# A change to a kernel

A Trainium2 kernel in raw Bass. Each change is traced through the code before it is run; then its result is given, and at the end why.

## The inputs

From the reference program:

~~~python
D_MODEL = 1024
BATCH = 1
SEQ = 256
DEPTH = 1
HEAD_DIM = 64
N_SWA_HEADS = 8
N_SWA_KV = 2
WINDOW = 128
BLOCK = 128
N_DSA_HEADS = 4
N_IDX_HEADS = 4
IDX_DIM = 64
TOPK_MAX = 256
N_MEM_HEADS = 4
MEM_LEN = 256
N_BRANCH = 3
D_FF = 4 * D_MODEL
ROPE_THETA = 10000.0
EPS = 1e-6
SWA_WIDTH = N_SWA_HEADS * HEAD_DIM
SWA_KV_WIDTH = N_SWA_KV * HEAD_DIM
DSA_WIDTH = N_DSA_HEADS * HEAD_DIM
MEM_WIDTH = N_MEM_HEADS * HEAD_DIM
IN_SPLITS = (SWA_WIDTH, SWA_KV_WIDTH, SWA_KV_WIDTH,
             DSA_WIDTH, HEAD_DIM, HEAD_DIM,
             N_IDX_HEADS * IDX_DIM, IDX_DIM, N_IDX_HEADS,
             MEM_WIDTH, N_BRANCH * D_MODEL)
D_IN = sum(IN_SPLITS)
DEPTH_2 = 2
N_A_LAYERS = DEPTH_2 // 2
N_B_LAYERS = DEPTH_2 - N_A_LAYERS
DN_ALPHA = (2.0 * DEPTH_2) ** 0.25
DN_BETA = (8.0 * DEPTH_2) ** -0.25
LN_EPS = 1e-5
FFN_DIM = int(math.ceil(8 * D_MODEL / 3 / 256)) * 256
SGU_HIDDEN = 4 * D_MODEL
SGU_HALF = SGU_HIDDEN // 2
SGU_GROUPS = 8
SGU_CHUNK = 128
N_HEADS = 16
def setup_inputs(seed=0):
    out = dict(first_inputs(seed))
    for name, value in second_inputs(seed + 1).items():
        if name != "x":
            out[name + "_2"] = value
    return out
def setup_inputs(seed=0):
    import zlib
    import numpy as np
    out = dict(_drawn_inputs(seed))
    spreads = {}
    factors = {'g_mix': 3.291,
     'b_gate': 8.0,
     'sinks': 23.624,
     'g_mem': 8.0,
     'g_mlp': 3.131,
     'g_final': 2.758,
     'rel_table_2': 4.062,
     'sgu_ln_g_2': 8.0,
     'sgu_ln_b_2': 51.02,
     'sgu_b_s_2': 4.737,
     'cmp_b1_2': 22.891}
    for name, (base, spread) in spreads.items():
        noise = np.random.default_rng([zlib.crc32(name.encode()), seed]).standard_normal(out[name].shape)
        drawn = base * np.exp(spread * noise) if base else spread * noise
        out[name] = jnp.asarray(drawn.astype(out[name].dtype))
    for name, factor in factors.items():
        out[name] = (out[name] * factor).astype(out[name].dtype)
    return out
~~~

## The kernel

This version passes the check below. Parts that the changes do not touch are left out, as marked.

~~~python
from contextlib import ExitStack
import numpy as np
import concourse.bass as bass
from concourse import mybir
F32 = mybir.dt.float32
I32 = mybir.dt.int32
BF16 = mybir.dt.bfloat16
F32R = mybir.dt.float32r
ACT = mybir.ActivationFunctionType
ALU = mybir.AluOpType
AX = mybir.AxisListType
P = 128
S = 256
NB = S // P
D = 1024
KT = D // P
HD = 64
UNIT = 2048
UC = UNIT // KT
SLOTS = 3
SPLIT = 3
AHEAD = SLOTS - 1
# ... lines 23 to 25 left out
BODY = 6
# ... lines 27 to 37 left out
MLP_CHUNKS = 4 * D // UC
FFN = 2816
FFN_CHUNKS = FFN // UC
# ... lines 41 to 46 left out
NH, NG = 16, 4
# ... lines 48 to 50 left out
N_FFN = 4
MLP_BODY, FFN_BODY = 3, 2
V_GMIX, V_GMEM, V_GMLP, V_GFIN, V_LNG, V_LNB, V_BG, N_VEC = 0, 1, 2, 3, 4, 10, 16, 19
V_B1, V_PE, N_COLV = KT * N_VEC, KT * N_VEC + 4, KT * N_VEC + 4 + 32
K_ID, K_SWA, K_CAUSAL, K_FREQ, K_ROW, N_CONST = 0, 128, 384, 640, 672, 673
KV_ORDER = (3, 5, 0, 1, 2, 4)
TOK = {0: 3, 1: 5, 3: 8}
def plan_units():
    u = [("proj", i) for i in range(N_PROJ)] + [("memkv", i) for i in range(2)]
    u += [("gate", i) for i in range(12)]
    u += [("pswa", 0), ("pswa", 1), ("pdm", 0), ("pdm", 1)]
    u += [("wout", i) for i in range(4)]
    u += [("mu", 0)]
    for c in range(1, MLP_CHUNKS):
        u += [("mu", c), ("md", c - 1)]
    u += [("md", MLP_CHUNKS - 1)]
    def ffn(f):
        out = [("w1", f, 0), ("w3", f, 0)]
        for c in range(1, FFN_CHUNKS):
            out += [("w1", f, c), ("w3", f, c), ("w2", f, c - 1)]
        return out + [("w2", f, FFN_CHUNKS - 1)]
# ... lines 72 to 80 stand in the diff
N_PAIR = NH // 2
MIX1 = [("I", 0), ("I", 1), ("I", 2), ("G", 1, 0), ("I", 3), ("S", 0, 0), ("S", 0, 1), ("G", 1, 1),
        ("S", 0, 2), ("S", 0, 3), ("S", 1, 0), ("G", 2, 0), ("S", 1, 1), ("S", 1, 2), ("S", 1, 3), ("G", 2, 1),
        ("G", 3, 0), ("T", 0), ("G", 3, 1), ("G", 4, 0), ("V", 0), ("S", 2, 0), ("S", 2, 1), ("S", 2, 2),
        ("G", 4, 1), ("T", 1), ("S", 2, 3), ("G", 5, 0), ("G", 5, 1), ("V", 1), ("S", 3, 0), ("S", 3, 1),
        ("S", 3, 2), ("G", 6, 0), ("G", 6, 1), ("T", 2), ("S", 3, 3), ("G", 7, 0), ("G", 7, 1), ("V", 2),
        ("G", 8, 0), ("G", 8, 1), ("T", 3), ("G", 9, 0), ("G", 9, 1), ("V", 3), ("G", 10, 0), ("G", 10, 1),
# ... lines 88 to 94 left out
def plan_tiles():
# ... lines 96 to 100 left out
    def ffn(f):
        out = [("f", f, c, t) for c in range(FFN_CHUNKS) for t in range(2)]
        return out[0:2] + [("ht", f)] + out[2:] if f in TOK else out
# ... lines 104 to 118 left out
    names += [("m", 0), ("hm", 0), ("m", 1), ("hm", 1), ("rel",)] + [("m", c) for c in range(2, MLP_CHUNKS)]
    names += norm(3) + ffn(0) + [("wst", i) for i in range(2)]
    names += half_norm(4, 0) + [("sv", 0, 0)] + half_norm(4, 1) + [("sv", 1, 0), ("sv", 0, 1), ("sv", 1, 1)]
    names += [("sv", i, b) for i in range(2, 8) for b in range(NB)]
    names += [("su", i) for i in range(16)] + [("mix", i) for i in range(16)]
    names += norm(5) + ffn(1)
# ... lines 125 to 131 stand in the diff
    names += [("qg",)] + [("q", i) for i in range(4)] + [("qt",), ("q", 4), ("cs", 0), ("q", 5)] + probs(0)
    names += [("q", 6), ("ct", 0), ("ov", 0), ("q", 7), ("cs", 1)]
    for i in range(1, N_PAIR):
        names += probs(i) + [("ov", i)]
        if i == 2:
            names += [("ct", 1)]
    names += norm(8) + ffn(3) + norm(9)
    held, out, turn = [0] * 8, {}, 0
    for seq, name in enumerate(names):
        if name[0] == "m":
            bank = name[1] % MLP_BODY
        elif name[0:2] == ("n", 2):
            bank = 2 + name[3]
        elif name[0] == "hm":
# ... lines 146 to 151 stand in the diff
            bank = 7
        else:
            bank, turn = turn % 4, turn + 1
        out[name] = (bank, held[bank], seq)
# ... lines 156 to 163 stand in the diff
EXTRA = SPLIT
LAST = {("wout", 3), ("md", MLP_CHUNKS - 1), ("so", 7), ("wo", 3)} | {("w2", f, FFN_CHUNKS - 1) for f in range(N_FFN)}
SECOND = {("w3", 0, 0), ("sv", 1), ("w3", 1, 0), ("kv", 5), ("q", 0), ("w3", 3, 0)}
BY_POOL = SECOND | {("pdm", 1)}
def plan_split_slots():
    slots, turn = [], 0
    for name in ORDER:
        if name not in SPLITS:
# ... lines 172 to 194 left out
def split_free(name):
    q = SPLITS[name]
    held = [n for n in ORDER if n in SPLITS and SPLITS[n] < q and split_slot(SPLITS[n]) == split_slot(q)]
# ... lines 198 to 200 left out
def arrival(u):
    held = [ORDER[j][0] for j in range(u % SLOTS, u + 1, SLOTS)]
    return 16 * (len(held) + held.count("pdm"))
TILES = plan_tiles()
# ... lines 205 to 223 left out
def two_blocks(nc, t, out):
    ctx = ExitStack()
    with ctx:
# ... lines 227 to 233 left out
        def sem(name):
            return ctx.enter_context(nc.semaphore(name))
# ... lines 236 to 240 left out
        ring = sb("ring", [P, SLOTS, UNIT])
# ... lines 242 to 254 left out
        hid_tok = hid[:, 2, :].rearrange("p (b c) -> p b c", b=NB)
# ... lines 256 to 258 left out
        two = sb("two", [P, 2, KT, S], F32R)
# ... lines 260 to 305 left out
        at = [0]
# ... lines 307 to 312 left out
        at = [NH // 2 * S]
        pc = take(at, NB, NH, 32, of=shared_rows)
        pcT = take(at, NG, S, of=shared_rows)
        at = [2 * KT * S]
# ... lines 317 to 320 left out
        at = [2 * KT * S]
# ... lines 322 to 334 left out
        at = [0]
# ... lines 336 to 342 left out
        at = [0]
        qT = take(at, 8, S)
        prob_late = take(at, 8, S)
        k_cmp = take(at, 2, 2, 2, S)
        k_att = take(at, 2, 2, 2, S)
        vv = take(at, 2 * NB, NG, HD)
        cx_all = take(at, 2 * 16 * NG * 16)
        cx = cx_all.rearrange("p (s j g i) -> p s j g i", s=2, j=16, g=NG)
        prob = [cx_all.rearrange("p (k s) -> p k s", k=8), k_cmp.rearrange("p a b c s -> p (a b c) s"), prob_late,
# ... lines 352 to 357 stand in the diff
        nsa_g = take(at, NB, 3 * NH)
        nsa_gT = take(at, S)[0:3 * NH, :]
        rel_dram = nc.dram_tensor("rel_scratch", (NH, P, N_REL), F32, kind="Internal")
        ident = const[:, K_ID:K_ID + P]
        mask_swa = const[:, K_SWA:K_SWA + S]
        mask_causal = const[:, K_CAUSAL:K_CAUSAL + S]
        freq = const[:, K_FREQ:K_FREQ + 32]
        row_valid = const[:, K_ROW:K_ROW + 1]
        arrived = [sem(f"arrived{i}") for i in range(SLOTS)]
        half_done = sem("half_done")
        unit_used = sem("unit_used")
        hi_ready = sem("hi_ready")
        split_ready = sem("split_ready")
        hT_rounded, hT_ready = sem("hT_rounded"), sem("hT_ready")
        tile_done = sem("tile_done")
        tile_read = [sem(f"tile_read{i}") for i in range(8)]
        x_in = [sem(f"x_in{b}") for b in range(NB)]
        mem_in, ident_in, const_in, vec_in, rel_in, sink_ld, pos_in = (
            sem(n) for n in ("mem_in", "ident_in", "const_in", "vec_in", "rel_in", "sink_ld", "pos_in"))
        fills = sem("fills")
# ... lines 378 to 383 stand in the diff
        var_ready, sd_ready, xn_ready = sem("var_ready"), sem("sd_ready"), sem("xn_ready")
        ht_rounded = sem("ht_rounded")
        angle_ready, trig_ready = sem("angle_ready"), sem("trig_ready")
        roped_ready = sem("roped_ready")
        score_done = sem("score_done")
        score_read = [sem(f"score_read{i}") for i in range(3)]
        neg_ready, exp_ready, prob_ready = sem("neg_ready"), sem("exp_ready"), sem("prob_ready")
        pv_done, o_read = sem("pv_done"), sem("o_read")
        merged_ready = sem("merged_ready")
        gated_parts = sem("gated_parts")
        act_ready, hid_rounded, hid_ready = sem("act_ready"), sem("hid_rounded"), sem("hid_ready")
        ws_ready, sgu_var, sgu_sd, v_ready = sem("ws_ready"), sem("sgu_var"), sem("sgu_sd"), sem("v_ready")
        k_swapped = [sem(f"k_swapped{i}") for i in range(4)]
        cx_ready = sem("cx_ready")
        hidc_ready = sem("hidc_ready")
        cscore_ready, cexp_ready, pc_ready = sem("cscore_ready"), sem("cexp_ready"), sem("pc_ready")
        o_rounded = sem("o_rounded")
        scored, score_taken, exps_ready = sem("scored"), sem("score_taken"), sem("exps_ready")
        probs_ready = sem("probs_ready")
        attended_rounded, attended_ready = sem("attended_rounded"), sem("attended_ready")
        merged_raw, merged_rounded = sem("merged_raw"), sem("merged_rounded")
        stored = sem("stored")
        dve_step, act_step, pool_step = sem("dve_step"), sem("act_step"), sem("pool_step")
        def bank_of(name):
            return banks[TILES[name][0]]
        def tile_ready(eng, name):
            eng.wait_ge(tile_done, TILES[name][2] + 1)
            return bank_of(name)
        def tile_copied(eng, name):
            eng.wait_ge(tile_read[TILES[name][0]], TILES[name][1] + 1)
        def frees(name):
# ... lines 415 to 422 stand in the diff
                return [r.rearrange("p k s -> p (k s)")[:, 0:n] for r in both_two]
            at = split_shift(q)
            return [split[:, place, part, at:at + n] for part in range(2)]
        def parts(name, k):
            return [r.rearrange("p (k c) -> p k c", k=k) for r in halves(SPLITS[name], width(name))]
        def chained(eng, step):
            count = [0]
            def link(ins):
                ins.then_inc(step, 1)
                count[0] += 1
                eng.wait_ge(step, count[0])
# ... lines 434 to 436 left out
        def attention(n):
            tiles = []
            if n < 2:
                for h in range(8):
                    kv, j = h // 4, h % 4
                    part = slice(64 * kv, 64 * kv + 64)
# ... lines 443 to 447 left out
            else:
                for b in range(NB):
                    for h in (0, 2, 1, 3):
                        part = slice(64 * (h % 2), 64 * (h % 2) + 64)
# ... lines 452 to 481 left out
        def _(sp):
            for b in range(NB):
                sp.dma_start(resid[:, b, :], t["x"][0, b * P:(b + 1) * P, :]).then_inc(x_in[b], 16)
# ... lines 485 to 489 left out
            w1 = [t["ffn_w1_2"][f // 2, f % 2].rearrange("(k p) c -> p k c", p=P) for f in range(N_FFN)]
            w3 = [t["ffn_w3_2"][f // 2, f % 2].rearrange("(k p) c -> p k c", p=P) for f in range(N_FFN)]
            w2 = [t["ffn_w2_2"][f // 2, f % 2].rearrange("(r k p) c -> r p k c", p=P, k=2) for f in range(N_FFN)]
            mu = t["w_mlp_in"][0].rearrange("(k p) c -> p k c", p=P)
            md = t["w_mlp_out"][0].rearrange("(r k p) c -> r p k c", p=P, k=2)
            def source(name):
                kind, i = name[0], name[-1]
                return {
# ... lines 498 to 502 left out
                    "mu": lambda: up(t["w_mlp_in"][0], i * UC),
                    "md": lambda: down(t["w_mlp_out"][0], i),
                    "w1": lambda: w1[name[1]][:, :, i * UC:(i + 1) * UC],
                    "w3": lambda: w3[name[1]][:, :, i * UC:(i + 1) * UC],
                    "w2": lambda: w2[name[1]][i],
                    "sv": lambda: up(t["sgu_w_in_2"][0], SGU + i * UC),
# ... lines 509 to 515 stand in the diff
                }[kind]()
# ... lines 517 to 527 stand in the diff
                                     w.rearrange("(k p) c -> p k c", p=P)[:, :, name[1] * 512:(name[1] + 1) * 512]
                                     ).then_inc(arrived[u % SLOTS], 16)
                    return
                src = source(name)
# ... lines 532 to 540 stand in the diff
                        s = (u + k) % SLOTS
                        view = src(i)
                        dst = ring[:, s, :].rearrange("p (k c) -> p k c", k=view.shape[1])
                        split = sp.snap(i * BODY + (AHEAD + q + k - SLOTS + 1))
                        sp.wait_ge(split_ready, split)
                        sp.dma_start(dst, view).then_inc(arrived[s], 16)
            def column(w, c):
# ... lines 548 to 565 stand in the diff
                    load((kind, i))
            load(("proj", 0))
            sp.wait_ge(vec_in, 16 * 9)
            sp.dma_start(const[:, P:N_CONST], t["consts"][:, P:N_CONST]).then_inc(const_in, 16)
            load(("proj", 1))
            sp.dma_start(memt, t["mem"][0].rearrange("(b p) d -> p b d", p=P)).then_inc(mem_in, 16)
            for i in range(2, N_PROJ):
                load(("proj", i))
            some("memkv", 2)
            some("gate", 12)
            some("pswa", 2)
            some("pdm", 2)
            some("wout", 4)
            load(("mu", 0))
            body = []
            for k in range(MLP_BODY):
                body += [column(mu, (MLP_BODY, k + 1)), rows(md, (MLP_BODY, k))]
            load_loop(("mu", 1), (MLP_CHUNKS - 1) // MLP_BODY, body)
            load(("md", MLP_CHUNKS - 1))
            ffn(0)
            some("sv", 8)
# ... lines 587 to 595 stand in the diff
            some("wo", 4)
            ffn(3)
            for b in range(NB):
                for h in range(2):
                    sp.wait_ge(xn_ready, 4 * 9 + 2 * b + h + 1)
                    sp.dma_start(out[0, b * P:(b + 1) * P, h * 512:(h + 1) * 512],
                                 resid[:, b, h * 512:(h + 1) * 512]).then_inc(stored, 16)
            sp.wait_ge(stored, 16 * 4)
        @block.tensor
        def _(pe):
            owed = [0]
            def mm(o, lhsT, rhs, start, stop):
                ins = pe.matmul(o, lhsT, rhs, start=start, stop=stop)
                return ins
            def settle(ins):
                if owed[0]:
                    ins.then_inc(unit_used, owed[0])
                    owed[0] = 0
            def open_tile(name):
                b, held, _ = TILES[name]
                if held:
                    pe.wait_ge(tile_read[b], held)
                return banks[b]
            def have(name):
                if name in SPLITS:
                    pe.wait_ge(split_ready, AHEAD + SPLITS[name] + 1)
                else:
                    u = UNITS[name]
                    pe.wait_ge(arrived[u % SLOTS], arrival(u))
# ... lines 625 to 664 left out
            def down_split(unit, act):
                for b in range(NB):
                    ins = down_half(unit, act, b)
                ins.then_inc(unit_used, 1)
            def down_last(before, last, n):
# ... lines 670 to 685 left out
                add(0, 1, 1).then_inc(unit_used, 1)
# ... lines 687 to 689 left out
                add(1, 1, 1).then_inc(unit_used, 1)
# ... lines 691 to 792 left out
            def index_scores(h):
                o = open_pair(("I", h))
                part = slice(64 * (h % 2), 64 * (h % 2) + 64)
# ... lines 796 to 801 left out
            def score_pair(n, p):
                tiles = attention(n)
# ... lines 804 to 810 left out
            def turn_probs(n, p):
                tiles = attention(n)
# ... lines 813 to 820 left out
            def values(n, p):
                tiles = attention(n)
# ... lines 823 to 825 left out
                for a in range(2):
                    _, _, w, _, _, _, v, part, col = tiles[2 * p + a]
# ... lines 828 to 869 left out
            def split_in_turn(first, k, i, tiles):
                q = SPLITS[first] + k
                pe.wait_ge(split_ready, i * BODY + (AHEAD + q + 1))
                return [r.rearrange("p (k c) -> p k c", k=tiles) for r in halves(q + BODY, UNIT)]
            def mlp(n):
# ... lines 875 to 909 left out
                def chunk_in_turn(k, i):
                    b, held, _ = TILES[("m", MLP_BODY + k + 1)]
                    pe.wait_ge(tile_read[b], i + (held - 1))
# ... lines 913 to 920 left out
                turns = (MLP_CHUNKS - 1) // MLP_BODY
# ... lines 922 to 942 left out
            def ffn(f, between=None):
# ... lines 944 to 947 left out
                def up_w3(tiles, w3):
                    for ft in range(2):
                        up_T_split(tiles[ft][:, S:2 * S], w3, ft * P, P).then_inc(tile_done, 1)
                    owed[0] += 1
                def first_by_features():
                    have(("w1", f, 0))
                    tiles = [open_tile(("f", f, 0, ft)) for ft in range(2)]
                    up_w1(tiles, parts(("w1", f, 0), KT))
# ... lines 956 to 959 left out
                def first_by_tokens(n):
# ... lines 961 to 964 left out
                    up_tok_split(o[:, S:2 * S], parts(("w3", f, 0), KT), UC, 0, turns=n).then_inc(tile_done, 1)
# ... lines 966 to 970 left out
                def turn_hidden():
# ... lines 972 to 974 left out
                    for ft in range(2):
                        for b in range(NB):
                            ins = turn(o[:, ft * S + b * P:ft * S + (b + 1) * P], hid_tok[:, b, ft * P:(ft + 1) * P])
                            settle(ins)
# ... lines 979 to 983 left out
                if f in TOK:
                    clear_acc()
                done = MLP_CHUNKS + f * FFN_CHUNKS + (8 if f else 0)
                def chunk(c):
                    have(("w1", f, c + 1))
                    tiles = [open_tile(("f", f, c + 1, ft)) for ft in range(2)]
# ... lines 990 to 995 stand in the diff
                        for m in range(2):
                            tile_copied(pe, ("ch", 1, m))
                        clear_acc()
                    have(("w2", f, c))
                    pe.wait_ge(hid_ready, done + c + 1)
                    return parts(("w2", f, c), 2), hidden_chunk(c % FFN_BODY)
                def chunk_in_turn(k, i):
                    tiles = []
                    w1 = split_in_turn(("w1", f, 1), 3 * k, i, KT)
                    for ft in range(2):
                        b, held, _ = TILES[("f", f, FFN_BODY + k + 1, ft)]
                        pe.wait_ge(tile_read[b], i + (held - 1))
                        tiles.append(banks[b])
                    up_w1(tiles, w1)
                    up_w3(tiles, split_in_turn(("w1", f, 1), 3 * k + 1, i, KT))
                    w2 = split_in_turn(("w1", f, 1), 3 * k + 2, i, 2)
                    pe.wait_ge(hid_ready, i * FFN_BODY + (done + k + 1))
                    return w2, hidden_chunk(k)
                turns = (FFN_CHUNKS - 1) // FFN_BODY
# ... lines 1015 to 1024 left out
                def last():
                    have(("w2", f, FFN_CHUNKS - 1))
                    pe.wait_ge(hid_ready, done + FFN_CHUNKS)
# ... lines 1028 to 1037 left out
            def first_two(units, tiles, n):
                for j in range(2):
                    have(units[j])
                    o = open_tile(tiles[j][0])
                    up_tok_split(o[:, 0:S], parts(units[j], KT), S, 0, None if j else n,
                                 turns=n if j else None).then_inc(tile_done, 1)
# ... lines 1044 to 1078 left out
            def gated_unit(i):
                have(("so", i))
                pe.wait_ge(hid_ready, MLP_CHUNKS + FFN_CHUNKS + i + 1)
# ... lines 1082 to 1085 left out
                    mix(ft)
            down_last(gated_unit(6), lambda: gated_unit(7), 5)
            ffn(1)
            first_two([("kv", s) for s in (3, 5)], [[("kv", s, b) for b in range(NB)] for s in (3, 5)], 6)
            for s in KV_ORDER[2:]:
                have(("kv", s))
                tiles = [open_tile(("kT", s, f)) for f in range(2)]
# ... lines 1093 to 1118 stand in the diff
            o = open_tile(("ck",))
            for half in range(2):
                for m in range(2):
                    ins = mm(o[half * 64:half * 64 + 64, 0:P], cw2[:, 0, m, :],
                             hidc[:, 0, m].rearrange("p g i -> p (g i)"), m == 0, m == 1)
                    settle(ins)
            ins.then_inc(tile_done, 1)
            for m in range(2):
                tile_copied(pe, ("ch", 1, m))
            o = open_tile(("cv",))
# ... lines 1129 to 1136 left out
            o = open_tile(("qg",))
            up_T_split(o[0:3 * NH, 0:S], parts(("qg", 0), KT), 0, 3 * NH, 7).then_inc(tile_done, 1)
# ... lines 1139 to 1145 left out
                tile_copied(pe, ("qg",))
# ... lines 1147 to 1151 left out
            def pair_scores(i):
                tile_copied(pe, ("q", i))
                for b in range(NB):
                    for br in range(2):
                        for hh in range(2):
                            p = 2 * b + hh
                            h, g, _, part, w = pair_tile(i, p)
# ... lines 1159 to 1256 left out
            down_half(unit, rows, 1).then_inc(unit_used, 1)
# ... lines 1258 to 1261 left out
        def _(act):
# ... lines 1263 to 1272 left out
            def round_unit(name, i=None, offset=0):
# ... lines 1274 to 1276 left out
                act.wait_ge(arrived[u % SLOTS], (0 if i is None else i * (16 * BODY // SLOTS)) + arrival(u))
                if i is not None or free:
                    act.wait_ge(unit_used, free)
                if name == ("wout", 3):
                    act.wait_ge(unit_used, UNITS[("pdm", 1)] + 1)
                elif name == ("so", 7):
                    act.wait_ge(hid_ready, MLP_CHUNKS + FFN_CHUNKS + 8)
                act.activation(halves(q if i is None else q + BODY, n)[0], ring[:, u % SLOTS, 0:n],
                               ACT.Copy).then_inc(hi_ready, 1)
            def round_next(name, k):
                round_unit(ORDER[UNITS[name] + k])
# ... lines 1288 to 1292 left out
            def gain(n, b, h):
# ... lines 1294 to 1303 left out
                ins.then_inc(frees(name), 1)
            def round_half(n, b, h):
                hi = both_two[0] if n == 1 else hT_hi
                tile_copied(act, ("n", n, b, h))
                act.activation(hi[:, 4 * h:4 * h + 4, b * P:(b + 1) * P], hT_tmp[:, 4 * h:4 * h + 4, b * P:(b + 1) * P],
                               ACT.Copy).then_inc(hT_rounded, 1)
# ... lines 1310 to 1321 left out
            def round_turned(n, b):
                for h in range(2):
                    o = tile_ready(act, ("n", n, b, h))
                    act.activation(hT_hi[:, 4 * h:4 * h + 4, b * P:(b + 1) * P],
                                   o[:, :].rearrange("p (k s) -> p k s", k=4), ACT.Copy).then_inc(hT_rounded, 1)
# ... lines 1327 to 1336 left out
            def copy_tile(name, dst, cols=S, scale=None):
# ... lines 1338 to 1342 left out
                ins.then_inc(frees(name), 1)
# ... lines 1344 to 1371 left out
            def gate(i, f):
# ... lines 1373 to 1375 left out
                act.activation(gate_tile(f), o[:, 0:S], ACT.Tanh, scale=0.5,
                               bias=colv[:, row:row + 1]).then_inc(frees(("g", f)), 1)
# ... lines 1378 to 1392 left out
            def copy_probs(n):
                tiles = attention(n)
                for p in range(4):
# ... lines 1396 to 1401 left out
                    act.activation(dst, src, ACT.Copy).then_inc(frees(("T", n, p)), 1)
            def copy_out(n):
                act.wait_ge(pv_done, 4 * n + 4)
                dst, src = out_place(n, 0)
                act.activation(dst, src, ACT.Copy).then_inc(o_rounded, 1)
# ... lines 1407 to 1420 left out
            for ft in range(KT):
                act.wait_ge(merged_raw, ft + 1)
                act.activation(hT_hi[:, ft, :], gate_tile(ft), ACT.Copy, scale=0.5).then_inc(merged_rounded, 1)
# ... lines 1424 to 1430 left out
            def mlp():
                first = ("mu", 1)
                seq = TILES[("m", 2)][2] + 1 - 2
                turns = (MLP_CHUNKS - 1) // MLP_BODY
                def relu(c):
                    bank, _, seq = TILES[("m", c)]
                    activate(bank, seq + 1, ACT.Relu, 2 * S)
                def round_hidden(c):
                    o = tile_ready(act, ("hm", c))
                    act.activation(hid_hi[:, c].rearrange("p f s -> p (f s)"), o[:, :], ACT.Copy).then_inc(ht_rounded, 1)
# ... lines 1441 to 1462 left out
            def ffn(f, following, between=None):
                first = ("w1", f, 1)
                def silu(c, ft):
                    bank, _, seq = TILES[("f", f, c, ft)]
                    activate(bank, seq + 1, ACT.Silu, S)
                def silu_in_turn(k, ft, i):
                    bank, _, seq = TILES[("f", f, FFN_BODY + k, ft)]
                    activate(bank, i * 2 * FFN_BODY + (seq + 1 - 2 * FFN_BODY), ACT.Silu, S)
                def rounds(c):
                    for j in range(3 * c + 1, 3 * c + 4):
                        round_next(first, j)
                if f in TOK:
                    silu(0, 0)
                    round_next(first, 1)
                    silu(0, 1)
                    round_next(first, 2)
                    o = tile_ready(act, ("ht", f))
                    act.activation(hid_hi[:, 0].rearrange("p f s -> p (f s)"), o[:, :], ACT.Copy).then_inc(ht_rounded, 1)
# ... lines 1481 to 1490 stand in the diff
                turns = (FFN_CHUNKS - 1) // FFN_BODY
                with act.Fori(1, turns - 1) as i:
                    for k in range(FFN_BODY):
                        silu_in_turn(k, 0, i)
                        silu_in_turn(k, 1, i)
                        for j in range(3 * k + 1, 3 * k + 4):
                            round_unit(first, i, j)
                for c in range(FFN_CHUNKS - 1 - FFN_BODY, FFN_CHUNKS - 1):
                    silu(c, 0)
                    silu(c, 1)
                    rounds(c)
                if following:
                    round_unit(following[0])
                silu(FFN_CHUNKS - 1, 0)
                silu(FFN_CHUNKS - 1, 1)
                if following:
                    round_unit(following[1])
# ... lines 1508 to 1514 left out
            def gelu_v(i, b):
                o = tile_ready(act, ("sv", i, b))
                act.activation(vtok[:, b, i * UC:(i + 1) * UC], o[:, 0:S], ACT.Gelu).then_inc(frees(("sv", i, b)), 1)
# ... lines 1518 to 1527 left out
            for i in range(8):
                for f in range(2):
                    o = tile_ready(act, ("su", 2 * i + f))
                    act.activation(uT[:, 2 * i + f, :], o[:, 0:S], ACT.Gelu).then_inc(frees(("su", 2 * i + f)), 1)
# ... lines 1532 to 1543 left out
            def copy_values(s, b):
                o = tile_ready(act, ("kv", s, b))
                act.activation(vv[:, (s - 3) // 2 * NB + b, :, 0:HD], o[:, 0:S].rearrange("p (g d) -> p g d", g=NG),
                               ACT.Copy).then_inc(frees(("kv", s, b)), 1)
# ... lines 1548 to 1554 left out
            for s in KV_ORDER[2:]:
                for f in range(2):
                    copy_tile(("kT", s, f), keys(key_slot[s], 0)[:, f, :])
                tile_copied(act, ("kT", s, 1))
                for half in range(2):
                    act.dma_start(keys(key_slot[s], 1)[64 * (1 - half):64 * (1 - half) + 64],
                                  keys(key_slot[s], 0)[64 * half:64 * half + 64]).then_inc(k_swapped[key_slot[s]], 16)
                if s == 0:
                    round_unit(("kv", 4))
                if s == 2:
                    round_unit(("w1", 2, 0))
            act.wait_ge(fills, 4)
            def compressed(s):
                for m in range(2):
                    o = tile_ready(act, ("ch", s, m))
# ... lines 1570 to 1578 stand in the diff
                    part = slice(64 * half, 64 * half + 64)
                    ins = act.activation(kcT[part, :, half, :],
                                         o[part, 0:P].rearrange("p (g i) -> p g i", g=NG)[:, :, 0:16], ACT.Copy)
                ins.then_inc(frees(("ck",)), 1)
            norm(7, ("q", 1), copy_compressed)
            o = tile_ready(act, ("cv",))
            for r in range(4):
                part = slice(32 * r, 32 * r + 32)
                ins = act.activation(vc[part, :, r * HD:(r + 1) * HD], o[part, 0:S].rearrange("p (g d) -> p g d", g=NG),
                                     ACT.Copy)
            ins.then_inc(frees(("cv",)), 1)
            o = tile_ready(act, ("qg",))
            act.activation(nsa_gT, o[0:3 * NH, 0:S], ACT.Tanh, scale=0.5).then_inc(frees(("qg",)), 1)
# ... lines 1592 to 1602 left out
            def pair_probs(i):
                for p in range(4):
                    o = tile_ready(act, ("pt", i, p))
                    w = P * (p // 2 + 1)
                    act.activation(probT[:, p].rearrange("p a k q -> p a (k q)")[:, :, 0:w],
                                   o[:, :].rearrange("p (a s) -> p a s", a=2)[:, :, 0:w],
                                   ACT.Copy).then_inc(frees(("pt", i, p)), 1)
# ... lines 1610 to 1613 left out
            def compressed_probs(c):
                o = tile_ready(act, ("ct", c))
                act.activation(pcT[:, 2 * c:2 * c + 2, :].rearrange("p g q -> p (g q)"), o[:, :],
                               ACT.Copy).then_inc(frees(("ct", c)), 1)
            def round_attended(i):
                if i == 0:
                    act.wait_ge(unit_used, UNITS[("q", 3)] + 1)
                o = tile_ready(act, ("ov", i))
                act.activation(hT_hi[:, i, :], o[:, 0:S], ACT.Copy).then_inc(attended_rounded, 1)
# ... lines 1623 to 1663 left out
        def _(dve):
            link = chained(dve, dve_step)
            dve.sem_inc(split_ready, AHEAD)
            def angles():
# ... lines 1668 to 1677 left out
                for k in range(4):
                    part = float(np.round(rest * 2.0 ** (5 + 8 * k)) / 2.0 ** (5 + 8 * k)) if k < 3 else float(np.float32(rest))
# ... lines 1680 to 1687 left out
            def low_unit(name, i=None, offset=0):
                u, q = UNITS[name] + offset, SPLITS[name] + offset
                dve.wait_ge(hi_ready, (0 if i is None else i * BODY) + (q + 1))
                if i is None and ORDER[u - 1] in BY_POOL:
                    dve.wait_ge(split_ready, AHEAD + q)
                n = width(name)
                hi, lo = halves(q if i is None else q + BODY, n)
                dve.tensor_tensor(lo, ring[:, u % SLOTS, 0:n], hi.bitcast(F32), ALU.subtract).then_inc(split_ready, 1)
            def low_next(name, k):
                low_unit(ORDER[UNITS[name] + k])
            def norm_rows(n):
# ... lines 1699 to 1701 left out
                for b in range(NB):
# ... lines 1703 to 1712 left out
                    if n == 1 and b == 0:
                        for bb in range(NB):
                            for h in range(2):
                                dve.wait_ge(tile_done, TILES[("n", 0, bb, h)][2] + 1)
                    dve.tensor_scalar(xn[:, b, :], src[:, b, :], rstd[:, b:b + 1], None, ALU.mult).then_inc(xn_ready, 2)
            def norm_turned(n):
                hi, lo = both_two if n == 1 else both_hT
                for b in range(NB):
                    if b == 1:
# ... lines 1722 to 1727 left out
                        ins.then_inc(frees(name), 1)
# ... lines 1729 to 1735 left out
            def add(n, b, h):
                if b and h:
                    dve.wait_ge(unit_used, UNITS[ACC_DONE[n]] + 1)
# ... lines 1739 to 1773 left out
            def low_turned(n, b):
                for h in range(2):
# ... lines 1776 to 1779 left out
                    dve.tensor_tensor(hT_lo[place], o[:, :].rearrange("p (k s) -> p k s", k=4),
                                      hT_hi[place].bitcast(F32), ALU.subtract).then_inc(frees(name), 1)
# ... lines 1782 to 1795 left out
            dve.tensor_copy(colv[:], o[:, 0:N_COLV]).then_inc(frees(("vec",)), 1)
# ... lines 1797 to 1871 left out
            def maxima(n):
                m = prob_place(n)
                if prob_held(n) is not None:
                    dve.wait_ge(tile_done, TILES[("T", prob_held(n), 3)][2] + 1)
                tiles = attention(n)
# ... lines 1877 to 1910 left out
            dve.wait_ge(unit_used, UNITS[("memkv", 1)] + 1)
# ... lines 1912 to 1948 left out
            for j in range(KT // 2):
                o = tile_ready(dve, ("mw", j))
                gated_branch(2 * j, o[:, 0:S])
                gated_branch(2 * j + 1, o[:, S:2 * S]).then_inc(frees(("mw", j)), 1)
# ... lines 1953 to 1955 left out
            for ft in range(KT):
# ... lines 1957 to 1960 left out
                dve.sem_inc(frees(("mg", ft)), 1)
# ... lines 1962 to 1973 left out
            def mlp():
                first = ("mu", 1)
                def hidden(c, i=None):
                    if i is None:
                        b, held, _ = TILES[("m", c)]
                        t0, t6, turn = 0, 0, 0
                    else:
                        b, held, _ = TILES[("m", MLP_BODY + c)]
                        t0, t6, turn, held = i * MLP_BODY, i * BODY, i, held - 1
                    x = c % MLP_BODY
                    dve.wait_ge(unit_used, t6 + (UNITS[first] - 2 * MLP_BODY + 2 + 2 * c))
                    dve.wait_ge(act_ready, t0 + (c + 1))
                    dve.tensor_tensor(hid[:, x, :], act_out[:, b, :], banks[b][:, :], ALU.mult).then_inc(tile_read[b], 1)
                    dve.wait_ge(tile_read[b], turn + (held + 1))
                    split_hidden(t0 + (c + 1 - 2), (hid[:, x, :], hid_hi[:, x], hid_lo[:, x])).then_inc(hid_ready, 1)
                def by_tokens(c):
                    name = ("m", c)
                    bank = TILES[name][0]
                    dve.wait_ge(act_ready, c + 1)
                    dve.tensor_tensor(hid[:, c, :], act_out[:, bank, :], banks[bank][:, :], ALU.mult).then_inc(frees(name), 1)
                def low_hidden(c):
                    o = tile_ready(dve, ("hm", c))
                    dve.wait_ge(ht_rounded, c + 1)
                    dve.tensor_tensor(hid_lo[:, c].rearrange("p f s -> p (f s)"), o[:, :],
                                      hid_hi[:, c].rearrange("p f s -> p (f s)").bitcast(F32),
                                      ALU.subtract).then_inc(frees(("hm", c)), 1)
                    tile_copied(dve, ("hm", c))
                    dve.sem_inc(hid_ready, 1)
                turns = (MLP_CHUNKS - 1) // MLP_BODY
# ... lines 2003 to 2013 left out
                dve.tensor_copy(rel_out, o[:, 0:N_REL]).then_inc(frees(("rel",)), 1)
# ... lines 2015 to 2029 left out
            def ffn(f, following):
# ... lines 2031 to 2033 left out
                def by_tokens(b):
                    bank = TILES[("f", f, 0, b)][0]
                    dve.wait_ge(act_ready, base + b + 1)
                    dve.scalar_tensor_tensor(out=hid_tok[:, b, :], in0=act_out[:, bank, 0:S], scalar=0.5,
                                             in1=banks[bank][:, S:2 * S], op0=ALU.mult,
                                             op1=ALU.mult).then_inc(tile_read[bank], 1)
                def low_hidden():
                    o = tile_ready(dve, ("ht", f))
                    dve.wait_ge(ht_rounded, 2 + sorted(TOK).index(f) + 1)
                    dve.tensor_tensor(hid_lo[:, 0].rearrange("p f s -> p (f s)"), o[:, :],
                                      hid_hi[:, 0].rearrange("p f s -> p (f s)").bitcast(F32),
                                      ALU.subtract).then_inc(frees(("ht", f)), 1)
                    tile_copied(dve, ("ht", f))
                    dve.sem_inc(hid_ready, 1)
                def hidden(c, ft, i=None):
                    if i is None:
                        b, held, _ = TILES[("f", f, c, ft)]
                        t4, t6, turn = 0, 0, 0
                    else:
                        b, held, _ = TILES[("f", f, FFN_BODY + c, ft)]
                        t4, t6, turn, held = i * 2 * FFN_BODY, i * BODY, i, held - 1
                    x = c % FFN_BODY
                    if ft == 0:
                        dve.wait_ge(unit_used, t6 + (UNITS[first] - 3 * FFN_BODY + 3 + 3 * c))
# ... lines 2058 to 2082 left out
                turns = (FFN_CHUNKS - 1) // FFN_BODY
# ... lines 2084 to 2161 left out
            for s in range(2):
                tile_copied(dve, ("kT", s, 1))
                dve.wait_ge(k_swapped[s], 32)
                for g in range(NG):
                    for odd in range(2):
                        part = slice(64 * odd, 64 * odd + 64)
# ... lines 2168 to 2363 left out
def shape_constants():
# ... lines 2365 to 2371 left out
    half = np.arange(32, dtype=np.float32)
# ... lines 2373 to 2396 left out
~~~

## The check

Each version is built for the chip and then run in the instruction-level simulator with its race detector on. The run must end, and the outputs must be finite and agree with the reference within bounds. A version can fail by a data race, a semaphore race, a deadlock, NaN or inf, wrong values, a read of memory that it has not written, or a refusal by the build. The simulator fills memory that was never written with NaN and refuses most reads of bytes that still belong to an earlier tile. The race detector takes semaphore waits and drains, with what follows from them, as order. Queue order serves between TensorE's matmuls and transposes, except in the row-tile case below; on another engine it does not order a compute instruction's write after an earlier compute instruction's read, whatever the distance. It also counts as data races, when nothing orders them, two engines on one PSUM bank and 32-partition quadrant, reads included; two matmuls from different row tiles of one tiling mode into one bank and quadrant; and two Pool instructions in which different Q7 cores both read or both write the same 16 partitions, the cores being counted from each operand's start partition. A wait on an engine's compute instruction covers its earlier compute instructions. Most reads of SBUF or PSUM bytes last written under another tensor's name are refused, padding included.

## Change 1, to the kernel above

~~~diff
--- before.py
+++ after.py
@@ -72,9 +72,8 @@
     u += ffn(0)
     u += [("sv", i) for i in range(8)] + [("su", i) for i in range(8)] + [("so", i) for i in range(8)]
     u += ffn(1)
-    u += [("kv", i) for i in KV_ORDER] + [("cw", i) for i in range(2)]
-    third = ffn(2)
-    u += third[0:1] + [("cw", 2)] + third[1:2] + [("cw", 3)] + third[2:]
+    u += [("kv", i) for i in KV_ORDER]
+    u += ffn(2)
     u += [("qg", 0)] + [("q", i) for i in range(4)] + [("wo", i) for i in range(4)]
     u += ffn(3)
     return u
@@ -125,7 +124,8 @@
     names += half_norm(6, 0) + [("kv", 3, 0)] + half_norm(6, 1) + [("kv", 5, 0), ("kv", 3, 1), ("kv", 5, 1)]
     names += [("kT", s, f) for s in (0, 1, 2, 4) for f in range(2)]
     third = ffn(2)
-    names += [("ch", 0, m) for m in range(2)] + third[0:2] + [("ch", 1, m) for m in range(2)] + third[2:]
+    names += [("cr", 0)] + [("ch", 0, m) for m in range(2)] + third[0:2]
+    names += [("cr", 1)] + [("ch", 1, m) for m in range(2)] + third[2:]
     names += half_norm(7, 0) + [("ck",), ("cv",)] + half_norm(7, 1)
     def probs(i):
         return [("pt", i, p) for p in range(4)]
@@ -146,6 +146,8 @@
             bank = 3 - name[1]
         elif name[0] == "rel":
             bank = 3
+        elif name == ("cr", 1):
+            bank = 4
         elif name[0:2] == ("ch", 1):
             bank = 5 + name[2]
         elif name[0] == "ov" and name[1] < N_PAIR - 3:
@@ -156,8 +158,7 @@
         held[bank] += 1
     return out
 UNITS = {name: i for i, name in enumerate(plan_units())}
-SPLITS = {name: i for i, name in enumerate(
-    n for n in plan_units() if n[0] != "cw")}
+SPLITS = dict(UNITS)
 SPLIT_NAMES = list(SPLITS)
 ORDER = plan_units()
 GATES = 12
@@ -352,6 +353,7 @@
                 xn_flat.rearrange("p (k s) -> p k s", k=8)]
         hidc = take(at, 2, 2, NG, 32)
         kcT = take(at, NG, 2, 16)
+        cmp_w = [a.rearrange("p a s -> p (a s)").rearrange("p (k c) -> p k c", k=KT) for a in (qT, prob_late)]
         vc = take(at, NG, 4 * HD)
         sc = take(at, 2, NB, 8, 16)
         cw2 = take(at, 2, 2, HD)
@@ -378,6 +380,7 @@
         gb_in = sem("gb_in")
         sgu_in = sem("sgu_in")
         cw2_in = sem("cw2_in")
+        cmp_in, cmp_used = [sem(f"cmp_in{h}") for h in range(2)], sem("cmp_used")
         rel_wide_ready, rel_stored, rel_back = (
             sem("rel_wide_ready"), sem("rel_stored"), [sem(f"rel_back{i}") for i in range(2)])
         cols_ready = sem("cols_ready")
@@ -415,8 +418,6 @@
             return tile_read[TILES[name][0]]
         def slot(name):
             return UNITS[name] % SLOTS
-        def up_unit(name):
-            return ring[:, slot(name), :].rearrange("p (k c) -> p k c", k=KT)
         def halves(q, n):
             place = split_slot(q)
             if place == EXTRA:
@@ -509,7 +510,6 @@
                     "su": lambda: up(t["sgu_w_in_2"][0], i * UC),
                     "so": lambda: down(t["sgu_w_out_2"][0], i),
                     "kv": lambda: up(t["kv_w_2"], i * UC),
-                    "cw": lambda: t["cmp_w1_2"][i // 2].rearrange("(h k p) c -> h p k c", h=2, p=P)[i % 2],
                     "qg": lambda: up(t["nsa_w_qg_2"][0], D, 48),
                     "q": lambda: up(t["nsa_w_qg_2"][0], i * UC),
                     "wo": lambda: down(t["nsa_w_o_2"][0], i),
@@ -517,11 +517,7 @@
             def load(name):
                 u = UNITS[name]
                 if u >= SLOTS:
-                    held = ORDER[u - SLOTS]
-                    if held in SPLITS:
-                        sp.wait_ge(split_ready, AHEAD + SPLITS[held] + 1)
-                    else:
-                        sp.wait_ge(unit_used, u - SLOTS + 1)
+                    sp.wait_ge(split_ready, AHEAD + SPLITS[ORDER[u - SLOTS]] + 1)
                 if name[0] == "pdm":
                     for j, w in enumerate((t["w_proj_dsa"][0], t["w_proj_mem"][0])):
                         sp.dma_start(ring[:, u % SLOTS, j * D:(j + 1) * D].rearrange("p (k c) -> p k c", k=2),
@@ -532,9 +528,15 @@
                 n = src.shape[1] * src.shape[2]
                 dst = ring[:, u % SLOTS, 0:n].rearrange("p (k c) -> p k c", k=src.shape[1])
                 sp.dma_start(dst, src).then_inc(arrived[u % SLOTS], 16)
-            def load_loop(first, turns, sources):
+            def load_cmp(s, h):
+                sp.dma_start(cmp_w[h], t["cmp_w1_2"][s].rearrange("(h k p) c -> h p k c", h=2, p=P)[h]
+                             ).then_inc(cmp_in[h], 16)
+            def load_loop(first, turns, sources, between=None):
                 u, q = UNITS[first], SPLITS[first]
-                for name in ORDER[u:u + BODY]:
+                load(first)
+                if between:
+                    between()
+                for name in ORDER[u + 1:u + BODY]:
                     load(name)
                 with sp.Fori(1, turns) as i:
                     for k, src in enumerate(sources):
@@ -548,18 +550,19 @@
                 return lambda i: w[:, :, bass.ds(sp.snap(i * (c[0] * UC) + c[1] * UC), UC)]
             def rows(w, c):
                 return lambda i: w[bass.ds(sp.snap(i * c[0] + c[1]), 1)].rearrange("r p k c -> (r p) k c")
+            def second_cmp():
+                sp.wait_ge(cmp_used, 1)
+                load_cmp(1, 0)
+                sp.wait_ge(tile_done, TILES[("cr", 0)][2] + 1)
+                load_cmp(1, 1)
             def ffn(f):
                 load(("w1", f, 0))
-                if f == 2:
-                    load(("cw", 2))
                 load(("w3", f, 0))
-                if f == 2:
-                    load(("cw", 3))
                 body = []
                 for k in range(FFN_BODY):
                     body += [column(w1[f], (FFN_BODY, k + 1)), column(w3[f], (FFN_BODY, k + 1)),
                              rows(w2[f], (FFN_BODY, k))]
-                load_loop(("w1", f, 1), (FFN_CHUNKS - 1) // FFN_BODY, body)
+                load_loop(("w1", f, 1), (FFN_CHUNKS - 1) // FFN_BODY, body, second_cmp if f == 2 else None)
                 load(("w2", f, FFN_CHUNKS - 1))
             def some(kind, n):
                 for i in range(n):
@@ -587,9 +590,13 @@
             some("su", 8)
             some("so", 8)
             ffn(1)
-            for i in KV_ORDER:
+            for i in KV_ORDER[0:4]:
                 load(("kv", i))
-            some("cw", 2)
+            sp.wait_ge(unit_used, UNITS[("w2", 1, FFN_CHUNKS - 1)] + 1)
+            for h in range(2):
+                load_cmp(0, h)
+            for i in KV_ORDER[4:]:
+                load(("kv", i))
             ffn(2)
             load(("qg", 0))
             some("q", 4)
@@ -990,6 +997,8 @@
                     up_w1(tiles, parts(("w1", f, c + 1), KT))
                     if c == 0 and f in TOK:
                         turn_hidden()
+                    elif c == 0:
+                        between(2)
                     have(("w3", f, c + 1))
                     up_w3(tiles, parts(("w3", f, c + 1), KT))
                     if c == 0 and f not in TOK:
@@ -1093,26 +1102,33 @@
                 for f in range(2):
                     up_T_split(tiles[f][:, 0:S], parts(("kv", s), KT), f * P, P).then_inc(tile_done, 1)
                 owed[0] += 1
-            def compress(s, h):
-                tiles = [bank_of(("ch", s, m)) if h else open_tile(("ch", s, m)) for m in range(2)]
-                have(("cw", 2 * s + h))
+            def compress(s):
+                o = open_tile(("cr", s))
+                pe.wait_ge(cx_ready, s + 1)
+                for h in range(2):
+                    pe.wait_ge(cmp_in[h], 16 * (s + 1))
+                    for j in range(8):
+                        part = slice(64 * (j % 2), 64 * (j % 2) + 64)
+                        ins = mm(o[part, 0:S], cx[:, s, 8 * h + j].rearrange("p g i -> p (g i)"), cmp_w[h][:, j, :],
+                                 h == 0 and j < 2, h == 1 and j >= 6)
+                        if j < 7:
+                            settle(ins)
+                    ins.then_inc(tile_done if h else cmp_used, 1)
+            def turn_compressed(s):
+                tile_copied(pe, ("cr", s))
                 for m in range(2):
-                    for j in range(8):
-                        ins = mm(tiles[m][:, 0:HD], up_unit(("cw", 2 * s + h))[:, j, m * P:(m + 1) * P],
-                                 cx[:, s, 8 * h + j].rearrange("p g i -> p (g i)"), h == 0 and j == 0,
-                                 h == 1 and j == 7)
-                        if j == 0:
-                            settle(ins)
-                    if h:
-                        ins.then_inc(tile_done, 1)
-                owed[0] += 1
-            pe.wait_ge(cx_ready, 1)
-            compress(0, 0)
-            compress(0, 1)
-            def second_compression(h):
-                pe.wait_ge(cx_ready, 2)
-                compress(1, h)
-            ffn(2, second_compression)
+                    o = open_tile(("ch", s, m))
+                    for half in range(2):
+                        part = slice(64 * half, 64 * half + 64)
+                        ins = mm(o[:, 0:HD], hid_tok[part, s, m * P:(m + 1) * P], ident[part, part], half == 0, half == 1)
+                    ins.then_inc(tile_done, 1)
+            compress(0)
+            def compression(step):
+                if step == 1:
+                    compress(1)
+                else:
+                    turn_compressed(step // 2)
+            ffn(2, compression)
             pe.wait_ge(cw2_in, 32)
             for m in range(2):
                 tile_copied(pe, ("ch", 0, m))
@@ -1481,10 +1497,14 @@
                     round_next(first, 3)
                 else:
                     round_unit(first)
+                    between(0)
                     silu(0, 0)
                     silu(0, 1)
-                    between()
-                    rounds(0)
+                    between(1)
+                    round_next(first, 1)
+                    round_next(first, 2)
+                    between(2)
+                    round_next(first, 3)
                 silu(1, 0)
                 silu(1, 1)
                 rounds(1)
@@ -1570,9 +1590,17 @@
                     act.activation(hidc[:, s, m, :, 0:N_CMP], o[:, 0:HD].rearrange("p (g i) -> p g i", g=NG)[:, :, 0:N_CMP],
                                    ACT.Gelu, bias=colv[:, V_B1 + 2 * s + m:V_B1 + 2 * s + m + 1]).then_inc(
                                        frees(("ch", s, m)), 1)
-            compressed(0)
+            def copy_raw(s):
+                o = tile_ready(act, ("cr", s))
+                act.activation(hid_tok[:, s, :], o[:, 0:S], ACT.Copy).then_inc(frees(("cr", s)), 1)
             round_unit(("w3", 2, 0))
-            ffn(2, (("qg", 0), ("q", 0)), lambda: compressed(1))
+            copy_raw(0)
+            def compression(step):
+                if step == 1:
+                    copy_raw(1)
+                else:
+                    compressed(step // 2)
+            ffn(2, (("qg", 0), ("q", 0)), compression)
             def copy_compressed():
                 o = tile_ready(act, ("ck",))
                 for half in range(2):
~~~

### Trace

1. Hunks in order.
- `plan_units`: the four `cw` units leave the ring order.
- `plan_tiles`: new tiles `("cr",0)` (rotating bank) and `("cr",1)` (bank 4).
- `SPLITS = dict(UNITS)`: split index equals unit index.
- `cmp_w`: two views [P, 8, 256] over `qT` and `prob_late`.
- New semaphores `cmp_in[0..1]`, `cmp_used`; `up_unit` removed; `cw` source removed.
- `load`: always waits on `split_ready`.
- `load_cmp`, `load_loop(between)`, `second_cmp`: DMAs into `cmp_w`, waits on `cmp_used` and `tile_done`.
- SP main: `load_cmp(0,h)` after four `kv` loads, behind `unit_used`.
- PE `chunk`: `between(2)` at c == 0 for f not in `TOK`.
- PE `compress`: 16 matmuls into `o[part, 0:S]`. `turn_compressed`: matmuls from `hid_tok[part]` and `ident[part, part]` into `o[:, 0:HD]`.
- ACT `ffn`: `between(0..2)`; `copy_raw` writes `hid_tok[:, s, :]`.

2. Shapes. `qT` is `take(at, 8, S)`, 2048 elements, and k=8 gives [P, 8, 256], the same view the old `cw` unit had from `cmp_w1_2`. In `compress`, lhsT `cx[:, s, 8h+j]` is [128, 64] (4 groups × 16), rhs is [128, 256], output [64, 256] at partition 0 or 64. All legal; no new space is taken.

3. Accumulation in `compress`. h=0, j=0 starts partitions 0-63; h=0, j=1 starts partitions 64-127; j=6 and j=7 of h=1 stop them. Does the start at j=1 clear the bits of j=0? The Trainium skill, PSUM — Partial Sum Buffer, limits the cleared region to the bank and the quadrants the matmul writes: quadrants 2-3 against 0-1. The groups are independent. All these matmuls contract over 128 partitions, one row tile, so queue order serves.

4. Semaphores of `compress`. s=0 waits `cmp_in[h] >= 16`, s=1 waits `>= 32`. The second DMA on `cmp_in[0]` is issued after `sp.wait_ge(cmp_used, 1)`, which the last h=0 matmul of s=0 raises, itself behind the wait for 16. The second DMA on `cmp_in[1]` follows `tile_done >= seq("cr",0)+1`, raised by the last h=1 matmul. Each DMA is alone in flight on its semaphore, and each overwrite follows the last read of its buffer. `settle(ins)` is skipped for j=7, so no instruction carries two increments; the debt from `kv 4` is paid at h=0, j=0.

5. Deadlock in `second_cmp`? SP order: kv 3, 5, 0, 1, cmp(0,·), kv 2, kv 4, w1(2,0), w3(2,0), w1(2,1), then the wait on `cmp_used`. `compress(0)` needs all `kv` units, `cx_ready` and `cmp_in`, all issued earlier. `load(("w1",2,1))` waits for the split of kv 4, rounded by ACT at `s == 0`. `load(("w3",2,0))` needs kv 2 split. The wait on `unit_used` for `("w2",1,last)` is raised in `down_last`, before any kv matmul needs a later load. No cycle among these lines.

6. First write into `qT` and `prob_late` bytes. These alias a shared region (`at = [0]`). The earlier users of that region are in lines left out; the wait on the end of `ffn(1)` on PE covers PE reads up to there, and the rest cannot be judged. The later writes of `qT` by `("q", i)` copies wait `tile_done` beyond `compress(1)`, which orders them after its reads.

7. Tile order against the plan: cr0, ch00, ch01, f(2,0,0), f(2,0,1), cr1, ch10, ch11, f(2,1,·). PE: `compress(0)`, then `between(0)` → `turn_compressed(0)`, w3 of chunk 0, `between(1)` → `compress(1)`, then in chunk 0 `up_w1`, `between(2)` → `turn_compressed(1)`, `up_w3`. The calls of `between(0)` and `between(1)` are in lines left out; if they stand where the old plan order implies, `tile_done` increments match the plan. Rotation: cr0 takes turn t, ch00 t+1, ch01 t+2, f tiles t+3 and t+4, so f(2,0,1) reuses the bank of cr0. `first_by_features` opens both f tiles first, waiting `tile_read` from `copy_raw(0)`, which ACT issues after `round_unit(("w3",2,0))`. That rounding needs `unit_used` for its split slot, computed in lines left out; kv 4's debt is settled inside `compress(0)`, so a wait up to there is met.

8. `hid_tok` as staging. `copy_raw(s)` writes `hid[:, 2, s*256:(s+1)*256]`. In `ffn`, `hidden` writes slot `ft` of `hid`, 0 or 1, and f=2 is not in `TOK`; slot 2 is idle. The last earlier readers are PE turns in `ffn(1)`, covered by `tile_ready(act, ("cr", s))`. `turn_compressed` waits `tile_copied(pe, ("cr", s))` before reading, and all 128 partitions × 256 columns were written. Read after write is closed by that wait.

9. Values of `turn_compressed`. out = `hid_tok[part].T @ I64`, [128, 64]; the sum of the even-j and odd-j partials, transposed, equals the old [128, 64] result. `half == 0` starts, `half == 1` adds; layout matches what `compressed(s)` reads.

10. Row tiles in `turn_compressed(0)`, m=0. half=0: `hid_tok[0:64, 0, 0:128]` and `ident[0:64, 0:64]`, contraction 64, start partition 0. half=1: `hid_tok[64:128, ...]` and `ident[64:128, 64:128]`, start partition 64. The Trainium skill, TensorE: Matmul & The Clock Gate, says the row position comes from where lhsT and rhs start in SBUF, so these are row tiles 0 and 64 of one 64×128 tiling mode. Both write `o[:, 0:HD]`: the same bank, all four quadrants, columns 0-63. Is anything between them? The loop is `for half in range(2): ... ins = mm(...)`; `mm` is a bare `pe.matmul`, and the only increment comes after the loop, `ins.then_inc(tile_done, 1)`. No wait, no drain. The check denies queue order across row tiles and counts two such matmuls into one bank and quadrant as a data race. The PSUM page reports the same on the chip: a collision error from 4 columns upward. The pair recurs four times (s, m in 0..1) and is unordered on every schedule.

11. Remaining places. Bank 4 for `("cr",1)`: no planned tile held it before, so `open_tile` issues no wait; banks 4-7 also appear to serve as accumulators, and `clear_acc()` at c == 0 waits only on `("ch",1,m)` copies, which follow `copy_raw(1)` on ACT and so cover it. ACT's `between(2)` now follows `round_next(first, 2)`, i.e. w2(2,0); PE's `between(2)` needs w1(2,1), `compressed(0)`, which frees the banks of the two f tiles opened before it, and `copy_raw(1)`, all earlier on ACT. With the `cw` units gone, `unit_used` counts follow `UNITS` on both sides.

12. Weighing. No printed line gives a refusal at build, a deadlock or a semaphore race ahead of `turn_compressed(0)`; steps 6 and 7 leave unseen lines open but show no fault. The finding of step 10 is certain: two matmuls from row tiles 0 and 64 accumulate into one bank with nothing ordering them. The forecast is a data race, first at `("ch", 0, 0)`.

Verdict before the run: it fails with a data race (chance of passing: 5 in 100).

### Result

The version failed with a data race.

~~~text
PsumBankConflict: PSUM bank conflict (core 0): PE WRITE(bank3) and the earlier PE WRITE(bank3) both use PSUM bank 3, partitions 0-31, and nothing orders them: the earlier instruction is PE instruction #6798 and engine PE is only synchronized with PE instructions through #6749. PSUM collision: two Tensor Engine matmuls from different row tiles (stationary operands at SBUF partitions 0 and 64, tiling mode 64x128) write the same PSUM bank quadrant (partitions 0-127 and 0-127) without ordering. The PE array runs different row tiles of one tiling mode concurrently; on trn2 this is NRT error 1004 (PSUM_COLLISION) at 4 or more fp32 columns per matmul and silently wrong sums at 1-2 columns.
Prior Instruction I-6628 :  PE Matmult wait:S[tile_read3]>=56 out=[dt.float32@bank3_set:[[512, 128], [1, 64]]] in=[dt.float32@const_set:[[673, 64], [1, 64]], dt.float32@hid_set+1024:[[1536, 64], [1, 128]]] start_tensor_calc=True stop_tensor_calc=False tile_size=(64, 128) tile_position=(0, 0) 
Current Instruction I-6629 :  PE Matmult out=[dt.float32@bank3_set:[[512, 128], [1, 64]]] in=[dt.float32@const_set+43136:[[673, 64], [1, 64]], dt.float32@hid_set+99328:[[1536, 64], [1, 128]]] start_tensor_calc=False stop_tensor_calc=True tile_size=(64, 128) tile_position=(64, 0)  update:S[tile_done]++1
~~~

## Trying a fix

Step 10 found it. I-6628 reads `hid_tok` and `ident` from partition 0 and I-6629 from partition 64, both into bank 3 for `("ch", 0, 0)`; offset 1024 is the start of `hid` slot 2. The repair must keep both matmuls in one row tile, since queue order serves there.

~~~diff
--- before.py
+++ after.py
@@ -1121,5 +1121,5 @@
                     for half in range(2):
                         part = slice(64 * half, 64 * half + 64)
-                        ins = mm(o[:, 0:HD], hid_tok[part, s, m * P:(m + 1) * P], ident[part, part], half == 0, half == 1)
+                        ins = mm(o[:, 0:HD], hid_tok[:, s, m * P:(m + 1) * P], ident[:, part], half == 0, half == 1)
                     ins.then_inc(tile_done, 1)
             compress(0)
~~~

Both matmuls now contract over all 128 partitions. The columns `ident[:, part]` select the same 64 rows of `hid_tok` and multiply the others by zero, so the sum is unchanged and queue order covers the accumulation. `copy_raw` has written every partition that is read. Counts, tiles and space stay as they were. The remaining risk is a fault hidden so far: the first use of `qT` and `prob_late`, or the left-out calls of `between`. Chance of passing: 82 in 100.

The patched version passed the check.

The run confirms that the fault is gone and that no second one lay behind it in the simulator; the patched version was not run on a chip. The patch cures the fault: both matmuls use one row tile, where queue order serves, and no wait is added. It gives up only the overlap of the two row tiles, which was the fault itself, and keeps the whole change. The try says that the repair must keep both matmuls in one row tile. That is too strict: a wait on a semaphore that the first matmul raises, placed before the second, would also order them.

## Why change 1 failed

The deciding rule stands in the message and in the Trainium skill, "PSUM — Partial Sum Buffer": different row tiles of one tiling mode may not write one bank and quadrant at once, and software must order them. Before the change, the removed `compress` contracted over all 128 partitions, so queue order was enough.

A chip would be harmed: at 64 columns per matmul, that page gives error 1004 when the writes overlap (not run on a chip).

The trace in hindsight. Step 10 decided it, by the right cause.

Step 6 left the earlier users of the `qT` and `prob_late` bytes to left-out lines. Step 7 rested on unseen calls of `between(0)` and `between(1)` and on the unseen wait for the split slot. Step 11 guessed that "banks 4-7 also appear to serve as accumulators". The patched version changes only the two operands of one line, so none of these doubts fails the check in the simulator. The trace named no second fault, and the run showed none.

To carry over. When a change adds matmuls whose operands are sliced to fewer than 128 partitions, compare the SBUF start partitions of those that write one PSUM bank and quadrant in one tiling mode: differing starts are different row tiles, which queue order does not order, so they need a wait or an explicit drain between them, separate banks or quadrants, or one common row tile. A full 128-partition operand with a column slice of the identity gives the same sum within one row tile, provided that the rows multiplied by zero have been written and are finite.
